# A change to a kernel

A Trainium2 kernel in raw Bass. Each change is traced through the code before it is run; then its result is given, and at the end why.

## The inputs

From the reference program:

~~~python
D_MODEL = 1024
BATCH = 1
SEQ = 512
DEPTH = 2
D_MIX = D_MODEL
D_CONV = D_MIX // 4
D_LRU = D_MIX // 4
D_ATTN = D_MIX // 2
CONV_KERNEL = 31
LRU_HEADS = 4
LRU_HEAD_DIM = D_LRU // LRU_HEADS
LRU_CONV = 4
LRU_C = 8.0
HEAD_DIM = 64
N_Q_HEADS = D_ATTN // HEAD_DIM
N_KV_HEADS = 2
GQA_REP = N_Q_HEADS // N_KV_HEADS
KV_DIM = N_KV_HEADS * HEAD_DIM
WINDOW = 128
BLOCK = 128
REL_BUCKETS = 32
REL_MAX_DIST = 128
D_FF = 2816
ALPHA = (2.0 * DEPTH) ** 0.25
BETA = (8.0 * DEPTH) ** -0.25
LN_EPS = 1e-5
D_IN = 2 * D_CONV + 2 * D_LRU + D_ATTN + 2 * KV_DIM
DEPTH_2 = 1
CTX_LEN = 256
GRID_W = 64
CHUNK = 128
ROWS_PER_CHUNK = CHUNK // GRID_W
EPS = 1e-6
SSD_HEAD_DIM = 64
SSD_HEADS = D_MODEL // SSD_HEAD_DIM
SSD_WIDTH = SSD_HEADS * SSD_HEAD_DIM
SSD_GROUPS = 4
SSD_STATE = 128
SSD_CONV = 3
DT_MIN = 0.001
DT_MAX = 0.1
GN = SSD_GROUPS * SSD_STATE
N_XBC = SSD_WIDTH + 2 * GN
N_SCAN = N_XBC + 2 * SSD_HEADS
MLP_WIDTH = D_MODEL
MLP_GROUP_DIM = 128
N_EXPERTS = 16
def setup_inputs(seed=0):
    out = dict(first_inputs(seed))
    for name, value in second_inputs(seed + 1).items():
        if name != "x":
            out[name + "_2"] = value
    return out
def setup_inputs(seed=0):
    import zlib
    import numpy as np
    out = dict(_drawn_inputs(seed))
    spreads = {}
    factors = {'lru_bx': 8.0, 'attn_sinks': 6.59, 'c_ctx_2': 2.76, 'd_skip_2': 8.0}
    for name, (base, spread) in spreads.items():
        noise = np.random.default_rng([zlib.crc32(name.encode()), seed]).standard_normal(out[name].shape)
        drawn = base * np.exp(spread * noise) if base else spread * noise
        out[name] = __import__('jax').numpy.asarray(drawn.astype(out[name].dtype))
    for name, factor in factors.items():
        out[name] = (out[name] * factor).astype(out[name].dtype)
    return out
~~~

## The kernel

This version passes the check below. Parts that the changes do not touch are left out, as marked.

~~~python
import concourse.bass as bass
from concourse import mybir
from contextlib import ExitStack
import numpy as np
def first_block_program(nc, d, mem):
    f32 = mybir.dt.float32
    ALU, ACT, AX = mybir.AluOpType, mybir.ActivationFunctionType, mybir.AxisListType
    ALPHA = (2.0 * 2) ** 0.25
    L, KT, FT, T = 2, 8, 22, 512
    HEADS, WIN = 8, 128
    SLOTS, HT, HK = 4, T // 2, FT // 2
    ctx = ExitStack()
    with ctx:
        arena, psum, scratch = mem["arena"], mem["psum"], mem["scratch"]
        cursor = [0]
        def place(*shape):
            size = int(np.prod(shape))
            v = arena[:, cursor[0]:cursor[0] + size]
            cursor[0] += size
            assert cursor[0] <= mem["size"], cursor[0]
            if len(shape) == 2:
                return v.rearrange("p (a b) -> p a b", b=shape[1])
            if len(shape) == 3:
                return v.rearrange("p (a b c) -> p a b c", b=shape[1], c=shape[2])
            return v
        def sem(name):
            return mem["sem"](name)
        xT = place(KT, T)
        ident = place(128)
        mod = place(49, 2)
        params2 = place(160)
        rT = place(KT, T)
        ring = [place(2048) for _ in range(SLOTS)]
        wsum_at = cursor[0]
# ... lines 35 to 42 left out
        lam_y, lam_z, lam_q, lam_s = place(L, 2), place(L, 2), place(L, 2), place(L, 2)
        sinks = place(L * HEADS)
        gate_w = place(4, 128)
# ... lines 46 to 58 stand in the diff
        blocks = [place(5, HT) for _ in range(2)]
        end = cursor[0]
        cursor[0] = hid_at
# ... lines 62 to 66 left out
        r_gate, i_gate, decay, mult = (place(2, T) for _ in range(4))
# ... lines 68 to 73 left out
        cursor[0] = max(cursor[0], end)
# ... lines 75 to 88 left out
        def w_blocks(slot, n):
            return ring[slot][:, 0:n * 512].rearrange("p (d k f c) -> p d k f c", d=2, f=2, c=128)
# ... lines 91 to 95 left out
        def col(c):
            return cur[:, c:c + 1]
        x_in, rows_in, more_rows, oh_in, sink_in, e_out, band_in = map(sem, (
# ... lines 99 to 106 stand in the diff
        unit_done, x_ready, silu_done = sem("unit_done"), sem("x_ready"), sem("silu_done")
        sums_ready, xs_ready, hid_ready, first_ready, r_ready = map(sem, (
            "sums_ready", "xs_ready", "hid_ready", "first_ready", "r_ready"))
        cur_ready = sem("cur_ready")
        acc_ready, centre_done, diff_ready, sq_ready, delta_done, delta_sq, var_done, small_var, std_ready = map(
            sem, ("acc_ready", "centre_done", "diff_ready", "sq_ready", "delta_done", "delta_sq",
                  "var_done", "small_var", "std_ready"))
        rstd_small, rstd_done, norm_ready = map(sem, ("rstd_small", "rstd_done", "norm_ready"))
        gw_ready, gw_used, xc_ready, gate_mm, gates_ready, decay_ready, m2_ready, mult_ready = map(
            sem, ("gw_ready", "gw_used", "xc_ready", "gate_mm", "gates_ready", "decay_ready",
                  "m2_ready", "mult_ready"))
        conv_ready, cmean_done, cdiff, csq, cvar_done, cstd, cnorm, y_act, y_dve = map(sem, (
            "conv_ready", "cmean_done", "cdiff", "csq", "cvar_done", "cstd", "cnorm", "y_act",
            "y_dve"))
        s_done, s_used, max_ready, exp_ready, prob_ready, tr_done, pt_ready, o_done, o_used = map(
            sem, ("s_done", "s_used", "max_ready", "exp_ready", "prob_ready", "tr_done",
                  "pt_ready", "o_done", "o_used"))
        UP, OUT = HK, 14
# ... lines 125 to 134 left out
        def landed(g):
            return 16 * sum(loads_of(h) for h in range(g % SLOTS, g + 1, SLOTS))
        NORM_ORDER = (0, 4, 1, 5, 2, 6, 3, 7)
        NORM_AT = (0, 4, 0, 4, 4, 0)
        def set_at(f, m):
            return 4 * ((m + (f == 2)) % 2)
# ... lines 141 to 145 left out
        def _(sp):
            sp.dma_start(x_tok, d["x"][0].rearrange("(t p) n -> p t n", p=128)).then_inc(x_in, 16)
# ... lines 148 to 155 stand in the diff
                to = w_blocks(slot, 4).rearrange("p d k f c -> p (d k) f c")
                for half in range(2):
                    cols = bass.ds((i + half * UP) * 128, 128)
                    sp.dma_start(to[:, :, half, :], tiles(d[name][l, s, :, cols])).then_inc(w_ready[slot], 16)
            def first_loads():
# ... lines 161 to 173 stand in the diff
                    first_loads()
                else:
                    pair(0, at, at, True)
                    pair(1, at + 2, at + 2, True)
                with sp.Fori(1, UP // 2) as i:
                    for p in range(2):
                        pair(i * 2 + p, i * 4 + (at + 2 * p), at + 2 * p, True)
                if f == 0:
                    sp.wait_ge(e_out, 16)
                    sp.dma_start(band, bass.AP(scratch.tensor, scratch.offset + WIN - 1,
# ... lines 184 to 190 stand in the diff
                    sp.wait_ge(unit_done, g - SLOTS + 1)
                    to = w_blocks(g % SLOTS, n).rearrange("p d k f c -> p d k (f c)")
                    for half in range(2):
                        r = (half * HK + k0) * 128
# ... lines 195 to 200 stand in the diff
                    sp.wait_ge(gw_used, l)
                sp.wait_ge(consts, 1)
# ... lines 203 to 207 left out
                for n, (kind, t) in enumerate(MIX):
                    g = mix_at(l) + n
                    slot = g % SLOTS
                    sp.wait_ge(unit_done, g - SLOTS + 1)
                    to = ring[slot][:, 0:KT * 128].rearrange("p (k c) -> p k c", c=128)
                    if kind == "q":
                        for h in range(2):
                            c = 1024 + 64 * (t + 4 * h)
                            sp.dma_start(to[:, :, 64 * h:64 * h + 64], tiles(d["w_in"][l, :, c:c + 64]))\
                              .then_inc(w_ready[slot], 16)
                    else:
                        c = COLS[kind] + 128 * t
                        for h in range(2):
                            sp.dma_start(to[:, 4 * h:4 * h + 4, :],
                                         tiles(d["w_in"][l, 512 * h:512 * h + 512, c:c + 128]))\
                              .then_inc(w_ready[slot], 16)
                for i in range(KT):
                    g = mix_at(l) + OUT + i
                    slot = g % SLOTS
                    sp.wait_ge(unit_done, g - SLOTS + 1)
                    to = ring[slot][:, 0:KT * 128].rearrange("p (k c) -> p k c", c=128)
                    cols = slice(i * 128, i * 128 + 128)
                    sp.dma_start(to[:, 0:4, :], tiles(d["w_out"][l, 0:512, cols])).then_inc(w_ready[slot], 16)
                    for h in range(2):
                        src = d["w_out"][l, 512 + 256 * h:768 + 256 * h, cols]
                        sp.dma_start(to[64 * h:64 * h + 64, 4:8, :],
                                     src.rearrange("(j p) c -> p j c", p=64)).then_inc(w_ready[slot], 16)
                ffn_loads(2 * l + 1)
        @block.gpsimd
        def _(pool):
            pool.memset(gate_w, 0.0)
            pool.memset(onesD, 1.0 / 1024)
            pool.memset(ones256, 1.0 / 256)
            pool.memset(ones768, 1.0 / 768)
# ... lines 242 to 249 stand in the diff
                pool.memset(row_of[32 * g:32 * g + 1, g, :], 1.0)
            pool.drain()
            pool.affine_select(out=ident, in_=ident, compare_op=ALU.not_equal, fill=1.0, base=0,
                               pattern=[[-1, 128]], channel_multiplier=1)
            pool.drain()
            pool.sem_inc(consts, 1)
# ... lines 256 to 271 left out
            for name, n in (("c_2", 8), ("c_ctx_2", 8), ("ada_b_2", 48), ("norm1_w_2", 8), ("norm2_w_2", 8),
                            ("conv_b_2", 16), ("ssd_norm_w_2", 8), ("final_norm_w_2", 8)):
                v = d[name] if len(d[name].shape) == 1 else d[name][0]
                pool.dma_start(rows[at:at + n, 4, :], v.rearrange("(k p) -> k p", p=128)).then_inc(more_rows, 16)
# ... lines 276 to 291 stand in the diff
                        pool.wait_ge(bank_free[0], l * 11 + 7 + i + 1)
                        pool.wait_ge(bank_free[1], l * 11 + 7 + i + 1)
# ... lines 294 to 297 left out
                    else:
                        for k in (2 * i, 2 * i + 1):
                            pool.drain()
                            last = pool.tensor_tensor(acc, acc, rT[:, k, :], ALU.add)
# ... lines 302 to 310 stand in the diff
            pe.sem_inc(set_free[0], 1)
            pe.wait_ge(consts, 1)
            pe.wait_ge(x_in, 16)
            for j, k in enumerate(NORM_ORDER):
                if j >= 2:
                    pe.wait_ge(x_ready, j - 1)
                for t in range(4):
                    mm = pe.transpose(bank(6 + j % 2)[:, t * 128:(t + 1) * 128],
                                      x_tok[:, t, k * 128:(k + 1) * 128], ident)
# ... lines 320 to 322 left out
            for l in range(L):
                pe.transpose(psum[:, 4, l * 132:l * 132 + 70], rows[0:70, 2 * l, :], ident[0:70, 0:70])
                mm = pe.transpose(psum[:, 4, l * 132 + 70:l * 132 + 132], rows[0:62, 2 * l + 1, :],
                                  ident[0:62, 0:62])
            pe.transpose(psum[:, 4, 264:376], rows[0:112, 4, :], ident[0:112, 0:112])
# ... lines 328 to 338 left out
            def norm_stats(n):
# ... lines 340 to 361 left out
                for g in range(4):
                    mm = pe.matmul(psum[:, at + 3, g * 128:g * 128 + 128], row_of[:, g, :], rstd,
# ... lines 364 to 374 stand in the diff
                        (1, HT, wv[:, 1, k, 1, :], T4), (2, 0, sv[:, 0, k, :], T1),
                        (2, HT, wv[:, 0, k, 1, :], T3))
                for b, c, w, x in left:
# ... lines 378 to 384 stand in the diff
                    if k_waits:
                        pe.wait_ge(xs_ready, f * 4 + k + 1)
# ... lines 387 to 394 stand in the diff
                at = ffn_at(f)
                def pair(i, slot, u):
# ... lines 397 to 404 stand in the diff
                pair(UP - 1, at + 2 * UP - 2, 2 * UP - 2)
                for u in range(DOWN):
                    g = at + 2 * UP + u
                    q, (k0, n) = u // 4, PARTS[u % 4]
# ... lines 409 to 425 stand in the diff
                    pe.wait_ge(s_used, l * 4 + n)
                if n == 2:
# ... lines 428 to 461 left out
            def mixer(l):
                def unit(n):
                    kind, _ = MIX[n]
                    side, g = n % 2, mix_at(l) + n
                    pe.wait_ge(w_ready[g % SLOTS], landed(g))
# ... lines 467 to 480 left out
                    mm.then_inc(unit_done, 1)
# ... lines 482 to 515 left out
                pe.sem_inc(gw_used, 1)
                for i in range(KT):
                    side, g = i % 2, mix_at(l) + OUT + i
                    pe.wait_ge(w_ready[g % SLOTS], landed(g))
# ... lines 520 to 529 left out
                    mm.then_inc(unit_done, 1)
# ... lines 531 to 536 left out
        def _(act):
# ... lines 538 to 556 left out
            act.wait_ge(consts, 1)
            act.activation(junk, eps_ln, ACT.Silu)
            for j, k in enumerate(NORM_ORDER):
# ... lines 560 to 567 stand in the diff
            act.dma_start(scratch, erow[0:HEADS, :].unsqueeze(1).to_broadcast([HEADS, 128, 3 * WIN]))\
               .then_inc(e_out, 16)
            act.wait_ge(consts, 1)
# ... lines 571 to 574 left out
                       .then_inc(sq_ready, 1)
            def norm(n, g):
                act.wait_ge(diff_ready, n * 4 + 4)
# ... lines 578 to 583 stand in the diff
                for j, k in enumerate(NORM_ORDER):
                    act.wait_ge(norm_ready, n * KT + j + 1)
                    act.activation(xT[:, k, :], rT[:, k, :], ACT.Identity, bias=col(LNB + g + k),
                                   scale=col(LNG + g + k)).then_inc(x_ready, 1)
            def ffn(f):
                at = ffn_at(f)
                def first_product(m, g, b0):
                    act.wait_ge(unit_done, g + 1)
                    act.copy(blocks[m][:, 4, :], psum[:, b0, 0:HT]).then_inc(first_ready, 1)
                def pair(i, g):
                    first_product(0, g, set_at(f, 0))
                    act.wait_ge(set_free[0], i + (f * 13 + 2))
                    act.activation(blocks[0][:, 0:4, :], blocks[0][:, 0:4, :], ACT.Silu).then_inc(silu_done, 1)
                    first_product(1, g + 1, set_at(f, 1))
                with act.Fori(0, UP) as i:
                    pair(i, i * 2 + at)
                n = f // 2 * 3 + f % 2 * 2
                act.activation(junk, eps_ln, ACT.Sqrt)
# ... lines 602 to 607 stand in the diff
                act.wait_ge(max_ready, l * 4 + n + 1)
                first = 0 if n else WIN
                for h in range(HEADS):
# ... lines 611 to 614 left out
            def copies(l, n):
                for r in range(4):
# ... lines 617 to 619 left out
                    act.copy(probT[:, 2 * r:2 * r + 2, first:, :], src[:, :, first:, :])\
                       .then_inc(pt_ready, 1)
                act.wait_ge(o_done, l * 4 + n + 1)
                act.copy(yT[:, 4:8, n * 128:(n + 1) * 128],
                         psum[:, n % 2, :].rearrange("p (j q) -> p j q", q=128)).then_inc(o_used, 1)
            def mixer(l):
                def put(n):
                    kind, t = MIX[n]
                    act.wait_ge(unit_done, mix_at(l) + n + 1)
# ... lines 629 to 651 left out
                for t in range(2):
                    last = act.activation(i_gate[:, t, :], bank(6 + t), ACT.Sigmoid, bias=col(BX + t))
                last.then_inc(gates_ready, 1)
                act.drain()
                for t in range(2):
                    act.activation(decay[:, t, :], r_gate[:, t, :], ACT.Exp, scale=col(C8 + t))
                    last = act.activation(mult[:, t, :], r_gate[:, t, :], ACT.Tanh, scale=col(NC8 + t))
                last.then_inc(decay_ready, 1)
# ... lines 660 to 682 left out
        def _(dve):
# ... lines 684 to 699 left out
            def norm(n, f):
# ... lines 701 to 718 left out
                for k in range(4):
# ... lines 720 to 723 left out
                        minus_delta(k + 2)
                    if f is not None and k:
# ... lines 726 to 739 stand in the diff
                    dve.wait_ge(unit_done, done)
                wv, sv = w_blocks(slot, n), w_sums(side, n)
# ... lines 742 to 748 left out
            def first_sums(f, u):
                g = ffn_at(f) + u
                sums(u, g % SLOTS, 4, landed(g), g - 1 if f == 2 else None)
            def collect(m, ready, b0):
                ps = psum[:, b0:b0 + 4, :].rearrange("p b (h t) -> p (b h) t", h=2)
                out = blocks[m]
                dve.wait_ge(first_ready, ready)
                dve.tensor_tensor(out[:, 0:5:4, :], out[:, 4:5, :].to_broadcast([128, 2, HT]), ps[:, 1:3, :],
                                  ALU.add)
                dve.drain()
                dve.tensor_tensor(out[:, 1:4:2, :], out[:, 4:5, :].to_broadcast([128, 2, HT]), ps[:, 4:6, :],
# ... lines 760 to 762 left out
                dve.tensor_tensor(out[:, 2:4, :], out[:, 3:4, :].to_broadcast([128, 2, HT]), ps[:, 3:5, :],
                                  ALU.add).then_inc(set_free[m], 1)
            def ffn(f):
                at = ffn_at(f)
                def pair(i, slot, g, loaded, last):
                    for m in range(2):
                        if last:
                            n = at + 2 * UP + m
# ... lines 771 to 781 stand in the diff
                    four = hid[:, B11:B11 + 4, h, :].rearrange("p b o t -> p b (o t)")
                    dve.tensor_tensor(four, blocks[0][:, 0:4, :], blocks[1][:, 0:4, :], ALU.mult)
# ... lines 784 to 791 left out
                with dve.Fori(0, UP // 2) as i:
# ... lines 793 to 796 left out
                pair(UP - 1, at + 2 * UP - 2, at + 2 * UP - 2, None, True)
                n = f // 2 * 3 + f % 2 * 2
                for u in range(DOWN):
                    g, q = at + 2 * UP + u, u // 4
                    if u + 2 < DOWN:
                        sums(u % 2, (g + 2) % SLOTS, PARTS[(u + 2) % 4][1], landed(g + 2), g + 1)
                    elif f == 1 and u + 2 == DOWN:
# ... lines 804 to 815 stand in the diff
                        dve.scalar_tensor_tensor(
                            out=rT[:, 2 * q:2 * q + 2, :].rearrange("p a b -> p (a b)"), in0=two,
# ... lines 818 to 820 left out
            def scores(l, n):
# ... lines 822 to 827 left out
                dve.tensor_reduce(mx[:, b, :], p, AX.X, ALU.max)
# ... lines 829 to 843 left out
            def taps(out, pad, n, w, bias):
                for c in range(n):
                    for t in range(2):
                        src = pad[:, t, c:c + T]
                        if c == 0:
                            last = dve.tensor_scalar(out[:, t, :], src, col(w + t), col(bias + t),
                                                     ALU.mult, ALU.add)
                        else:
                            last = dve.scalar_tensor_tensor(out=out[:, t, :], in0=src,
# ... lines 853 to 858 left out
            def mixer(l):
# ... lines 860 to 873 left out
                def recurrent_in(t):
                    n = 10 + t
                    dve.wait_ge(unit_done, mix_at(l) + n + 1)
# ... lines 877 to 915 left out
                for i in range(KT):
                    dve.wait_ge(unit_done, mix_at(l) + OUT + i + 1)
# ... lines 918 to 929 left out
            dve.tensor_copy(params2, psum[:, 4, 264:424]).then_inc(par2_ok, 1)
# ... lines 931 to 937 left out
            dve.sem_inc(set_free[1], 1)
# ... lines 939 to 960 left out
            dve.scalar_tensor_tensor(out=lam_s, in0=lam, scalar=0.0, in1=lam_s, op0=ALU.min,
                                     op1=ALU.subtract)
# ... lines 963 to 971 stand in the diff
                ffn(2 * l)
                mixer(l)
                ffn(2 * l + 1)
def second_mixer_program(nc, d, mem):
    f32 = mybir.dt.float32
    ALU, ACT, AX = mybir.AluOpType, mybir.ActivationFunctionType, mybir.AxisListType
    KT, T, C = 8, 512, 256
    NT, NC, CH = 4, 2, 128
# ... lines 980 to 983 left out
    with ctx:
        arena, psum = mem["arena"], mem["psum"]
        cursor = [0]
        def place(*shape):
            size = int(np.prod(shape))
            v = arena[:, cursor[0]:cursor[0] + size]
            cursor[0] += size
            assert cursor[0] <= mem["size"], cursor[0]
            if len(shape) == 2:
                return v.rearrange("p (a b) -> p a b", b=shape[1])
            if len(shape) == 3:
                return v.rearrange("p (a b c) -> p a b c", b=shape[1], c=shape[2])
            return v
        def sem(name):
            return mem["sem"]("m_" + name)
        res = place(KT, T)
        ident = place(128)
        mod = place(49, 2)[:, 1:, :]
# ... lines 1002 to 1035 left out
        before = arena[:, scan_at:scan_at + 4096]
# ... lines 1037 to 1056 left out
        HT = T // 2
# ... lines 1058 to 1081 left out
        s = {n: sem(n) for n in names}
        w_ready = [sem("w_ready0"), sem("w_ready1")]
        bank_free = [sem("bank_free0"), sem("bank_free1")]
        unit_done = s["unit_done"]
# ... lines 1086 to 1090 left out
        joint_in = [sem("joint_in0"), sem("joint_in1"), sem("joint_in2")]
# ... lines 1092 to 1095 left out
        def _(sp):
            def slot_free(pair, side):
                sp.wait_ge(unit_done, 2 * pair + side + 1)
            def tiles(w):
                return w.rearrange("(k p) c -> p k c", p=128)
# ... lines 1101 to 1120 left out
            sp.dma_start(w_dt, tiles(d["w_in_2"][0, :, 2048:2080])).then_inc(s["wdt_in"], 16)
# ... lines 1122 to 1143 left out
            def joint_load(u, name, c0):
                if u:
                    sp.wait_ge(unit_done, JOINT + u)
# ... lines 1147 to 1163 left out
        def _(pool):
# ... lines 1165 to 1171 left out
            pool.sem_inc(s["ones_ok"], 1)
# ... lines 1173 to 1175 left out
            pool.sem_inc(s["pads_ok"], 1)
# ... lines 1177 to 1189 left out
            pool.sem_inc(s["consts"], 1)
# ... lines 1191 to 1204 left out
        def _(pe):
            pe.sem_inc(unit_done, 2)
            pe.sem_inc(bank_free[0], 1)
            pe.sem_inc(bank_free[1], 1)
# ... lines 1209 to 1237 left out
            def units(pair0, n, x, width):
                with pe.Fori(0, n) as i:
                    for side in range(2):
# ... lines 1241 to 1244 left out
                        mm.then_inc(unit_done, 1)
# ... lines 1246 to 1263 left out
            def unit(m, x, ready=None):
# ... lines 1265 to 1271 left out
                mm.then_inc(unit_done, 1)
# ... lines 1273 to 1317 left out
            pe.wait_ge(s["consts"], 1)
# ... lines 1319 to 1357 left out
            def v_half(j):
# ... lines 1359 to 1373 left out
                mm.then_inc(unit_done if half else s["vh_done"], 1)
# ... lines 1375 to 1417 left out
            def joint_unit(u, x, x_sum):
                m = u % 2
                wv, sv, b0 = w_blocks(u), wsum[m], 4 * m
# ... lines 1421 to 1436 left out
                mm.then_inc(unit_done, 1)
# ... lines 1438 to 1453 left out
        def _(act):
# ... lines 1455 to 1459 left out
            def scan_units(pair0, n, pad, width, dst, tile0=0):
                act.wait_ge(s["pads_ok"], 1)
                with act.Fori(0, n) as i:
                    for side in range(2):
                        act.wait_ge(unit_done, (i + pair0) * 2 + side + 3)
                        act.copy(pad[:, side, 1:1 + width], psum[:, side, 0:width]).then_inc(bank_free[side], 1)
# ... lines 1466 to 1478 left out
            def token_copies(n, round0):
                for r in range(3 * n):
# ... lines 1481 to 1483 left out
                    act.copy(to, bank(6 + r % 2)).then_inc(s["tr_used"], 1)
# ... lines 1485 to 1515 left out
            def u_out(m, k):
                act.wait_ge(unit_done, m + 3)
# ... lines 1518 to 1520 left out
            def decay_matrices(n):
# ... lines 1522 to 1528 left out
                for way, m, ready in ((1, db, "fb_ready"), (0, df, "ff_ready")):
                    for h in range(4):
                        at = H * way + 4 * g + h
                        last = act.activation(m[:, b, h, :], m[:, b, h, :], ACT.Exp,
                                              bias=nacum[:, c, at:at + 1])
                    last.then_inc(s[ready], 1)
            decay_matrices(0)
            for n in range(NT * G):
                if n + 1 < NT * G:
                    decay_matrices(n + 1)
                if n < 8:
                    at, half = n // 2, n % 2
                    if half:
                        act.wait_ge(unit_done, VP * 2 + at + 3)
# ... lines 1543 to 1549 left out
                if n == 8:
                    act.drain()
                    act.sem_inc(s["v_gelu"], 1)
            act.wait_ge(s["ws_tr"], 1)
            for r in range(2):
                last = act.copy(ws_T[:, 4 * r:4 * r + 4, :].rearrange("p a b -> p (a b)"), bank(2 + r))
            last.then_inc(s["ws_ok"], 1)
            act.wait_ge(s["v_mean"], 1)
            for t in range(NT):
                if t:
                    act.drain()
                last = act.activation(sq_v, v_tok[:, t, :], ACT.Square, accum_out=v_var[:, t:t + 1])
# ... lines 1562 to 1567 left out
            for n in range(8):
                act.wait_ge(unit_done, ZP * 2 + n + 3)
                if n >= 2:
                    act.wait_ge(s["z_ok"], n - 1)
                act.activation(z_s[:, n % 2, :], bank(n % 2), ACT.Silu).then_inc(bank_free[n % 2], 1)
# ... lines 1573 to 1577 left out
            for u in range(20):
                act.wait_ge(unit_done, JOINT + u + 3)
                act.copy(blocks[u % 4][:, 4, :], psum[:, 4 * (u % 2), 0:HT]).then_inc(s["first_ok"], 1)
# ... lines 1581 to 1585 left out
        def _(dve):
# ... lines 1587 to 1601 left out
            dve.sem_inc(s["rootl_ok"], 1)
# ... lines 1603 to 1606 left out
            dve.sem_inc(s["zero_ok"], 1)
# ... lines 1608 to 1637 left out
            def scan_units(pair0, n, pad, width, tile0=0):
                with dve.Fori(0, n) as i:
                    for side in range(2):
# ... lines 1641 to 1644 left out
                        for c in (1, 2):
                            dve.drain()
                            last = dve.scalar_tensor_tensor(out=o, in0=pad[:, side, c:c + width], scalar=w[c],
                                                            in1=o, op0=ALU.mult, op1=ALU.add)
                        last.then_inc(s["conv_done"], 1)
# ... lines 1650 to 1670 left out
            def pass_state(k):
# ... lines 1672 to 1677 left out
                b0 = st_banks(k)[0]
# ... lines 1679 to 1685 left out
            dve.sem_inc(s["rootc_ok"], 1)
# ... lines 1687 to 1692 left out
            dve.sem_inc(s["dt_part_ok"], 1)
# ... lines 1694 to 1704 left out
            dve.wait_ge(s["consts"], 1)
# ... lines 1706 to 1723 left out
            def masked(n):
# ... lines 1725 to 1728 left out
                for m, at, mask in ((df, 2 + 3 * b, mask_f), (db, 3 + 3 * b, mask_b)):
                    last = dve.tensor_tensor(m[:, b, :, :], psum[:, at, :].rearrange("p (h i) -> p h i", i=CH),
                                             mask.unsqueeze(1).to_broadcast([128, 4, CH]), ALU.add)
                last.then_inc(s["tm_ready"], 1)
# ... lines 1733 to 1744 left out
            def skip(n):
# ... lines 1746 to 1748 left out
                for t in range(2):
                    k = 2 * g + t
                    last = dve.scalar_tensor_tensor(out=y[:, k, chunk], in0=xbc[:, k, chunk],
# ... lines 1752 to 1754 left out
                last.then_inc(s["y_used"], 1)
# ... lines 1756 to 1768 left out
            for t in range(NT):
                last = dve.tensor_scalar(v_tok[:, t, :], v_tok[:, t, :], v_sum[:, t:t + 1], None, ALU.subtract)
            last.then_inc(s["v_mean"], 1)
# ... lines 1772 to 1798 left out
            def weight_sums(u):
                side = u % 2
                dve.wait_ge(joint_in[(u + 2) % 3], u // 3 * 32 + 32)
                if u >= 2:
                    dve.wait_ge(unit_done, JOINT + u + 1)
# ... lines 1804 to 1852 left out
            for u in range(20):
# ... lines 1854 to 1870 left out
                elif u % 4 >= 2:
# ... lines 1872 to 1876 left out
                    if u % 4 == 3:
                        other = blocks[2][:, 0:4, :].rearrange("p b t -> p (b t)")
# ... lines 1879 to 1887 left out
def experts_program(nc, d, mem):
    f32 = mybir.dt.float32
    ALU, ACT, AX = mybir.AluOpType, mybir.ActivationFunctionType, mybir.AxisListType
    KT, T, NT, E, CAP, D = 8, 512, 4, 16, 64, 1024
    PAIRS, SLOTS = E // 2, 12
    ctx = ExitStack()
    with ctx:
        arena, psum = mem["arena"], mem["psum"]
        cursor = [0]
        def place(*shape):
            size = int(np.prod(shape))
            v = arena[:, cursor[0]:cursor[0] + size]
            cursor[0] += size
            assert cursor[0] <= mem["size"], cursor[0]
            if len(shape) == 2:
                return v.rearrange("p (a b) -> p a b", b=shape[1])
            if len(shape) == 3:
                return v.rearrange("p (a b c) -> p a b c", b=shape[1], c=shape[2])
            return v
        res = place(KT, T)
        ident = place(128)
        mod = place(49, 2)[:, 1:, :]
# ... lines 1910 to 1947 left out
        s = {n: mem["sem"]("e_" + n) for n in (
# ... lines 1949 to 1953 left out
        w_ready = [mem["sem"](f"e_w_ready{i}") for i in range(SLOTS)]
        block = ctx.enter_context(nc.Block())
        @block.sync
        def _(sp):
# ... lines 1958 to 1963 left out
            with sp.Fori(0, PAIRS) as q:
                for u in range(3 * KT):
# ... lines 1966 to 1968 left out
                    sp.dma_start(ring[u % SLOTS], src.rearrange("e p c -> p e c"))\
                      .then_inc(w_ready[u % SLOTS], 16)
# ... lines 1971 to 1975 left out
        def _(pool):
# ... lines 1977 to 1981 left out
            pool.sem_inc(s["consts"], 1)
        @block.tensor
        def _(pe):
            pe.sem_inc(s["unit_used"], SLOTS)
            pe.sem_inc(s["y_free"], 1)
            pe.wait_ge(s["consts"], 1)
# ... lines 1988 to 2017 left out
            pe.transpose(psum[:, 1, 0:128], root, ident).then_inc(s["root_tr"], 1)
# ... lines 2019 to 2057 left out
            def pair(q, first, more):
                pe.wait_ge(s["xg_act"], q + 1)
                pe.wait_ge(s["xg_dve"], q + 1)
                for u in range(2 * KT):
                    pe.wait_ge(w_ready[u % SLOTS], q * 32 + (u // SLOTS) * 16 + 16)
# ... lines 2063 to 2103 left out
        def _(act):
# ... lines 2105 to 2130 left out
            def gathered():
                for k in range(4):
                    last = act.activation(xg[:, k, :], psum[:, 4, k * 128:(k + 1) * 128], ACT.Identity,
# ... lines 2134 to 2165 left out
        def _(dve):
# ... lines 2167 to 2225 left out
            for e0, e1 in ((0, 2), (2, E)):
                for t in range(NT):
                    last = dve.tensor_tensor(one_hot[:, t, e0 * CAP:e1 * CAP].rearrange("p (e c) -> p e c", c=CAP),
# ... lines 2229 to 2234 left out
            def gathered():
                for k in range(4, KT):
                    last = dve.tensor_scalar(xg[:, k, :], psum[:, 5, (k - 4) * 128:(k - 3) * 128],
# ... lines 2238 to 2302 left out
def build(nc, d):
    f32 = mybir.dt.float32
    size = 53000
    scratch = nc.dram_tensor("band_scratch", (8, 128, 384), f32, kind="Internal").ap()
    d["res_scratch"] = nc.dram_tensor("residual_scratch", (128, 8, 512), f32, kind="Internal").ap()
    with ExitStack() as ctx:
        mem = {"arena": ctx.enter_context(nc.sbuf_tensor("arena", [128, size], f32)),
               "psum": ctx.enter_context(nc.psum_tensor("psum", [128, 8, 512], f32)),
               "scratch": scratch, "size": size}
        for program in (first_block_program, second_mixer_program, experts_program):
            sems = []
            def sem(name):
                sems.append(nc.alloc_semaphore(name))
                return sems[-1]
            mem["sem"] = sem
# ... lines 2318 to 2334 left out
~~~

## The check

Each version is built for the chip and then run in the instruction-level simulator with its race detector on. The run must end, and the outputs must be finite and agree with the reference within bounds. A version can fail by a data race, a semaphore race, a deadlock, NaN or inf, wrong values, a read of memory that it has not written, or a refusal by the build. The simulator fills memory that was never written with NaN and refuses most reads of bytes that still belong to an earlier tile.

## Change 1, to the kernel above

~~~diff
--- before.py
+++ after.py
@@ -46,13 +46,12 @@
         band = place(HEADS, 2 * WIN)
         acc = place(T)
         junk = place(1)
+        ada_part = arena[:, cursor[0]:cursor[0] + 256]
         dsq, vstd, rstd = place(128), place(128), place(128)
         eps_ln, eps_conv = place(1), place(1)
-        silu_c = place(2, KT)
-        ada_slot = place(KT, 128)
-        ada_prod = place(2, KT, 128)
-        ada_acc = place(2, 128)
-        ones_col = place(1)
+        silu_c = place(KT, 32)
+        ada_slot = place(KT, 256)
+        ada_rows = place(4, 256)
         mx, nmx, esink, esum, rsum = (place(2, HEADS) for _ in range(5))
         hid_at = cursor[0]
         hid = place(7, HK, HT)
@@ -99,8 +98,8 @@
             "x_in", "rows_in", "more_rows", "oh_in", "sink_in", "e_out", "band_in"))
         consts, x_tr, par_tr, par_ok, e_mm, e_ok, y_exp, y_in, lam_ok = map(sem, (
             "consts", "x_tr", "par_tr", "par_ok", "e_mm", "e_ok", "y_exp", "y_in", "lam_ok"))
-        ada_in, ada_prods, ada_ready, silu_ok, par2_ok = map(sem, (
-            "ada_in", "ada_prods", "ada_ready", "silu_ok", "par2_ok"))
+        ada_in, ada_mm, ada_out, ada_rows_in, ada_tr, silu_ok, par2_ok = map(sem, (
+            "ada_in", "ada_mm", "ada_out", "ada_rows_in", "ada_tr", "silu_ok", "par2_ok"))
         w_ready = [sem(f"w_ready{i}") for i in range(SLOTS)]
         bank_free = [sem("bank_free0"), sem("bank_free1")]
         set_free = [sem("set_free0"), sem("set_free1")]
@@ -148,8 +147,14 @@
             def tiles(w):
                 return w.rearrange("(k p) c -> p k c", p=128)
             def ada_load(a):
-                sp.wait_ge(ada_prods, a + 1)
-                sp.dma_start(ada_slot, tiles(d["ada_w_2"][0, :, bass.ds(a * 128, 128)])).then_inc(ada_in, 16)
+                if a:
+                    sp.wait_ge(ada_mm, a)
+                sp.dma_start(ada_slot, tiles(d["ada_w_2"][0, :, a * 256:a * 256 + 256])).then_inc(ada_in, 16)
+            def ada_send(a):
+                sp.wait_ge(ada_out, a + 1)
+                for g in range(4):
+                    sp.dma_start(ada_rows[2 * a:2 * a + 2, g, :], ada_part[32 * g:32 * g + 2, :])\
+                      .then_inc(ada_rows_in, 16)
             def up_load(l, s, name, i, g, slot, waits):
                 if waits:
                     sp.wait_ge(unit_done, g - SLOTS + 1)
@@ -161,13 +166,10 @@
                 for i in range(2):
                     up_load(0, 0, "ffn_w_gate", i, 2 * i, 2 * i, False)
                     up_load(0, 0, "ffn_w_up", i, 2 * i + 1, 2 * i + 1, False)
-                    if i == 0:
-                        ada_load(0)
-                ada_load(1)
+                ada_load(0)
             def ffn_loads(f):
                 l, s, at = f // 2, f % 2, ffn_at(f)
                 def pair(i, g, slot, waits):
-                    ada_load(i + f * 12)
                     up_load(l, s, "ffn_w_gate", i, g, slot % SLOTS, waits)
                     up_load(l, s, "ffn_w_up", i, g + 1, (slot + 1) % SLOTS, waits)
                 if f == 0:
@@ -184,7 +186,6 @@
                                                [[3 * WIN - 1, 128], [128 * 3 * WIN, HEADS], [1, 2 * WIN]]))\
                       .then_inc(band_in, 16)
                 pair(UP - 1, at + 2 * UP - 2, at + 2 * UP - 2, True)
-                ada_load(f * 12 + UP)
                 for u in range(DOWN):
                     g = at + 2 * UP + u
                     q, (k0, n) = u // 4, PARTS[u % 4]
@@ -195,6 +196,11 @@
                         sp.dma_start(to[:, half, :, :],
                                      tiles(d["ffn_w_down"][l, s, r:r + n * 128, q * 256:q * 256 + 256]))\
                           .then_inc(w_ready[g % SLOTS], 16)
+                    if u >= 4 and u % 2 == 0:
+                        a = 6 * f + (u - 4) // 2
+                        if a + 1 < 24:
+                            ada_load(a + 1)
+                        ada_send(a)
             for l in range(L):
                 ffn_loads(2 * l)
                 if l:
@@ -242,8 +248,7 @@
             pool.memset(eps_ln, 1e-5 / ALPHA ** 2)
             pool.memset(row_of, 0.0)
             pool.memset(eps_conv, 1e-5)
-            pool.memset(ones_col, 1.0)
-            pool.memset(ada_acc, 0.0)
+            pool.memset(silu_c, 0.0)
             pool.memset(ident, 0.0)
             pool.drain()
             for g in range(4):
@@ -276,16 +281,6 @@
                 at += n
             pool.dma_start(rows[0:48, 5, :], d["conv_w_2"][0].rearrange("s (k p) -> (s k) p", p=128))\
               .then_inc(more_rows, 16)
-            pool.sem_inc(ada_prods, 1)
-            pool.wait_ge(silu_ok, 1)
-            def ada_products(a):
-                pool.wait_ge(ada_in, a * 16 + 16)
-                pool.wait_ge(ada_ready, a + 1)
-                for w in range(2):
-                    last = pool.tensor_tensor(ada_prod[:, w, :, :], ada_slot,
-                                              silu_c[:, w, :].unsqueeze(2).to_broadcast([128, KT, 128]),
-                                              ALU.mult)
-                last.then_inc(ada_prods, 1)
             def sum_tiles(l, n):
                 for i in range(3):
                     if n == 1:
@@ -302,9 +297,6 @@
                 last.then_inc(acc_ready, 1)
             for l in range(L):
                 for n in range(3):
-                    if n != 1:
-                        with pool.Fori(0, UP + 1) as i:
-                            ada_products(i + (2 * l + n // 2) * 12)
                     sum_tiles(l, n)
         @block.tensor
         def _(pe):
@@ -364,11 +356,26 @@
                                    start=True, stop=True)
                 mm.then_inc(rstd_done, 1)
                 keep_clock(2 if n % 3 == 1 else 4 - at, (1, 7, 7)[n % 3])
-            def ada_column(a, b0):
-                pe.wait_ge(ada_ready, a + 2)
-                for w in range(2):
-                    pe.matmul(psum[:, b0 + 3, HT + w:HT + w + 1], ada_acc[:, w, :], ones_col,
-                              start=False, stop=True, skip_group_check=True)
+            def ada_chunk(f, j):
+                a, q = 6 * f + j, j // 2
+                b = set_at(f, (q + 1) % 2) + j % 2
+                pe.wait_ge(ada_in, 16 * a + 16)
+                if a == 0:
+                    pe.wait_ge(silu_ok, 1)
+                pe.wait_ge(set_free[(q + 1) % 2], f * 13 + UP + (q + 1) // 2 + 1)
+                for h in range(2):
+                    for g in range(4):
+                        mm = pe.matmul(psum[32 * g:32 * g + 32, b, 0:256], silu_c[:, 4 * h + g, :],
+                                       ada_slot[:, 4 * h + g, :], start=(h == 0), stop=(h == 1))
+                mm.then_inc(ada_mm, 1)
+            def ada_columns():
+                pe.wait_ge(ada_rows_in, 64 * 24)
+                for h in range(2):
+                    for g in range(4):
+                        mm = pe.matmul(psum[:, set_at(3, 0) + 1, 48 * h:48 * h + 48],
+                                       ada_rows[0:48, g, h * 128:h * 128 + 128], ident[0:48, 0:48],
+                                       start=(g == 0), stop=(g == 3))
+                mm.then_inc(ada_tr, 1)
             def products(b0, wv, sv, k, right, first, last):
                 left = ((0, 0, wv[:, 0, k, 0, :], B11), (0, HT, wv[:, 1, k, 0, :], B21),
                         (3, 0, sv[:, 2, k, :], B22), (1, 0, sv[:, 1, k, :], T2),
@@ -378,7 +385,7 @@
                     mm = pe.matmul(psum[:, b0 + b, c:c + HT], w, right(x), start=(first and c == 0),
                                    stop=last, skip_group_check=True)
                 return mm
-            def up_unit(f, m, slot, k_waits, column):
+            def up_unit(f, m, slot, k_waits):
                 b0 = set_at(f, m)
                 wv, sv = w_blocks(slot, 4), w_sums(m, 4)
                 for k in range(4):
@@ -387,8 +394,6 @@
                     right = {B11: xT[:, k, 0:HT], B21: xT[:, k + 4, 0:HT], B22: xT[:, k + 4, HT:],
                              T1: x_sum[:, 0, k, 0, :], T3: x_sum[:, 0, k, 1, :],
                              T2: x_sum[:, 1, k, 0, :], T4: x_sum[:, 1, k, 1, :]}
-                    if k == 3 and column is not None:
-                        ada_column(column, b0)
                     mm = products(b0, wv, sv, k, right.get, k == 0, k == 3)
                 mm.then_inc(unit_done, 1)
             def ffn(f):
@@ -397,8 +402,7 @@
                     for m in range(2):
                         pe.wait_ge(sums_ready, u + (f * FFN_U + m + 1))
                         pe.wait_ge(set_free[m], i + (f * 13 + 1))
-                        up_unit(f, m, (slot + m) % SLOTS, slot == at and m == 0,
-                                i + f * 12 if m else None)
+                        up_unit(f, m, (slot + m) % SLOTS, slot == at and m == 0)
                 with pe.Fori(0, UP // 2) as i:
                     for p in range(2):
                         pair(i * 2 + p, at + 2 * p, i * 4 + 2 * p)
@@ -409,17 +413,21 @@
                     pe.wait_ge(sums_ready, f * FFN_U + 2 * UP + u + 1)
                     if u % 4 == 0:
                         pe.wait_ge(set_free[q % 2], f * 13 + UP + q // 2 + 1)
+                        if q:
+                            pe.wait_ge(ada_out, 6 * f + 2 * q)
                     if u == 13:
                         norm_centre(f // 2 * 3 + f % 2 * 2)
                     wv, sv = w_blocks(g % SLOTS, n), w_sums(u % 2, n)
                     for k in range(n):
                         if q == 0:
                             pe.wait_ge(hid_ready, f * HK + k0 + k + 1)
-                        if q == 1 and k0 + k == HK - 1:
-                            ada_column(f * 12 + UP, set_at(f, 1))
                         mm = products(set_at(f, q % 2), wv, sv, k, lambda b: hid[:, b, k0 + k, :],
                                       k0 + k == 0, k0 + k == HK - 1)
                     mm.then_inc(unit_done, 1)
+                    if u % 2 == 0 and u < 12:
+                        ada_chunk(f, u // 2)
+                    if u == 14 and f == 3:
+                        ada_columns()
                 norm_stats(f // 2 * 3 + f % 2 * 2)
             def scores(l, n):
                 if n:
@@ -560,8 +568,8 @@
                 act.wait_ge(x_tr, j + 1)
                 act.copy(xT[:, k, :], bank(6 + j % 2)).then_inc(x_ready, 1)
             act.wait_ge(par2_ok, 1)
-            act.activation(silu_c.rearrange("p w k -> p (w k)"), params2[:, 0:16], ACT.Silu)\
-               .then_inc(silu_ok, 1)
+            act.activation(silu_c[:, :, 0:2].rearrange("p k w -> p w k"),
+                           params2[:, 0:16].rearrange("p (w k) -> p w k", w=2), ACT.Silu).then_inc(silu_ok, 1)
             act.wait_ge(y_in, 1)
             act.activation(lam_y, lam_y, ACT.Exp).then_inc(y_exp, 1)
             act.wait_ge(e_ok, 1)
@@ -578,6 +586,7 @@
                 for k in (6, 7):
                     act.activation(xT[:, k, :], rT[:, k, :], ACT.Square).then_inc(sq_ready, 1)
                 act.wait_ge(delta_done, n * 2 + 2)
+                act.wait_ge(ada_rows_in, 64 * (6, 6, 12, 18, 18, 24)[n])
                 act.activation(dsq, psum[:, NORM_AT[n] + 3, 0:128], ACT.Square).then_inc(delta_sq, 1)
                 act.wait_ge(small_var, n + 1)
                 act.activation(vstd, vstd, ACT.Sqrt, bias=eps_ln).then_inc(std_ready, 1)
@@ -602,6 +611,13 @@
                 for q in range(4):
                     if q == 3:
                         early_squares(n)
+                    else:
+                        for j in (2 * q, 2 * q + 1):
+                            a, b = 6 * f + j, set_at(f, (q + 1) % 2) + j % 2
+                            act.wait_ge(ada_mm, a + 1)
+                            if a:
+                                act.wait_ge(ada_rows_in, 64 * a)
+                            act.copy(ada_part, psum[:, b, 0:256]).then_inc(ada_out, 1)
                     first_product(q % 2, at + 2 * UP + 4 * q + 3, set_at(f, q % 2))
                 norm(n, f % 2 * 16)
             def exps(l, n):
@@ -726,14 +742,12 @@
                         x_sums(k - 1, n * KT + 8 + 2 * k)
                 if f is not None:
                     x_sums(3, n * KT + 16)
-            def put_modulation(a, b):
-                dve.tensor_tensor(mod[:, bass.ds(a + 1, 1), :].rearrange("p a b -> p (a b)"),
-                                  psum[:, b, HT:HT + 2],
-                                  params2[:, bass.ds(a + 16, 1)].to_broadcast([128, 2]), ALU.add)
-            def ada_reduce(a):
-                dve.wait_ge(ada_prods, a + 2)
-                dve.tensor_reduce(ada_acc, ada_prod.rearrange("p w k c -> p w c k"), AX.X, ALU.add)\
-                   .then_inc(ada_ready, 1)
+            def put_modulation(b):
+                dve.wait_ge(ada_tr, 1)
+                dve.tensor_tensor(mod[:, 1:49, :].rearrange("p (c h) w -> p c w h", h=2),
+                                  psum[:, b, 0:96].rearrange("p (h c w) -> p c w h", w=2, h=2),
+                                  params2[:, 16:64].rearrange("p (c h) -> p c h", h=2).unsqueeze(2)
+                                  .to_broadcast([128, 24, 2, 2]), ALU.add)
             def sums(side, slot, n, loaded, done):
                 dve.wait_ge(w_ready[slot], loaded)
                 if done is not None:
@@ -771,11 +785,7 @@
                             sums(m, n % SLOTS, PARTS[m][1], landed(n), g + (m + 1))
                         else:
                             sums(m, (slot + 2 + m) % SLOTS, 4, loaded[m], g + (m + 1))
-                        if m:
-                            put_modulation(i + f * 12, set_at(f, 1) + 3)
                         collect(m, i * 2 + (f * 26 + m + 1), set_at(f, m))
-                        if m == 0:
-                            ada_reduce(i + f * 12)
                     dve.drain()
                     dve.wait_ge(silu_done, i + (f * UP + 1))
                     h = bass.ds(i, 1)
@@ -804,12 +814,9 @@
                         first_sums(f + 1, 0)
                     if u == 12:
                         early_diffs(n)
-                    if u == 4:
-                        ada_reduce(f * 12 + UP)
+                    if u == 14 and f == 3:
+                        put_modulation(set_at(f, 0) + 1)
                     if u % 4 == 3:
-                        if q == 1:
-                            dve.wait_ge(unit_done, g + 1)
-                            put_modulation(f * 12 + UP, set_at(f, 1) + 3)
                         collect(q % 2, f * 26 + 2 * UP + q + 1, set_at(f, q % 2))
                         dve.drain()
                         two = blocks[q % 2][:, 0:4, :].rearrange("p b t -> p (b t)")
@@ -963,9 +970,7 @@
             dve.drain()
             dve.tensor_scalar(pv[:, :, C8:C8 + 2], lam_s, 8.0, None, ALU.mult)
             dve.tensor_scalar(pv[:, :, NC8:NC8 + 2], lam_s, -8.0, None, ALU.mult)
-            dve.wait_ge(consts, 1)
-            dve.drain()
-            dve.sem_inc(ada_ready, 1)
+            dve.drain()
             for l in range(L):
                 dve.wait_ge(x_ready, l * 24 + 8)
                 dve.tensor_copy(cur, params[:, l * CL:(l + 1) * CL]).then_inc(cur_ready, 1)
~~~

### Trace

1. Hunks, in order.
- Placement: `ada_part` is an alias of 256 words at the cursor. `silu_c` becomes (8,32), `ada_slot` (8,256), `ada_rows` (4,256). `ada_prod`, `ada_acc` and `ones_col` go.
- Semaphores: `ada_mm`, `ada_out`, `ada_rows_in`, `ada_tr` replace `ada_prods`, `ada_ready`.
- SP: `ada_load` fetches 256 columns, `ada_send` issues four row DMAs. The calls move from the pair loop to down units u = 4, 6, ..., 14.
- Pool: memset of `silu_c`. The ada products and their waits are removed.
- PE: `ada_chunk` and `ada_columns` replace `ada_column`; there is a new wait on `ada_out` at q > 0.
- ACT: strided Silu output, a `ada_rows_in` wait in `norm`, and copies from PSUM into `ada_part` for q = 0..2.
- DVE: one `put_modulation` at f = 3, u = 14. The reduces, the `consts` wait and the `ada_ready` increment are removed.

2. Space. Old: 16+1024+2048+256+1 = 3345 words. New: 256+2048+1024 = 3328 words. The arena use shrinks by 17 words, so the cursor assertion holds.

3. Alias. `ada_part` covers the 256 words taken next by `dsq` (128) and `vstd` (128); `rstd` is outside. Can a send still read it when `norm` writes `dsq`? ACT waits `64 * (6, 6, 12, 18, 18, 24)[n]`. With n = 0,2,3,5 for f = 0..3, the chunks sent by then are 6, 12, 18, 24, and mixers n = 1, 4 repeat 6 and 18. All match. The printed writer of `dsq` sits behind that wait. The DVE writer of `vstd` is left out; the names `delta_sq`, then `small_var`, put it after `dsq`. In the other direction, ACT reaches the next block's copy only after `norm_ready`, which follows the use of `rstd`.

4. Initial contents. `pool.memset(silu_c, 0.0)` precedes the drain and `consts`. ACT has `act.wait_ge(consts, 1)` before it writes columns 0:2, and PE waits for `silu_ok` at a = 0. The 30 zero columns are therefore defined. Four matmuls with M = 32 write partitions 0-127 of bank b, so `act.copy(ada_part, psum[:, b, 0:256])` reads only written PSUM.

5. Accumulation in a chunk. h = 0 starts quadrants g = 0..3; h = 1 adds. Does the start for g = 1 clear g = 0? The Trainium skill's PSUM page makes the zero region bank × written quadrants, and each output is exactly one quadrant. No bits of another group are cleared. The operands are K = 128, M = 32, N = 256 at output partitions 0/32/64/96, the column tile positions the TensorE page allows.

6. Banks of a chunk, f = 0. j = 0,1 (q = 0) use set 1, banks 4,5; j = 2,3 use banks 0,1; j = 4,5 use banks 4,5. Waits: j = 0 needs `set_free[1]` ≥ 12 = initial 1 + 11 up collects. j = 2 needs `set_free[0]` ≥ 13, which includes collect q = 0. j = 4 needs `set_free[1]` ≥ 13, which includes collect q = 1. For f = 2 the banks swap through `set_at`, with the same m. Before q = 1, 2, 3 PE waits `ada_out` ≥ 6f+2, +4, +6, so the copies have finished before products overwrite the banks. The start matmuls of `products` then clear each bank afresh.

7. Cycle hunt, f = 0. Chunk 0 follows unit 0 and needs load 0, issued in `first_loads`. Chunk 1 follows unit 2 and needs load 1, issued at SP u = 4 after unit 0 and `ada_mm` 1. SP `ada_send(0)` needs copy 0, which needs only chunk 0. Copy 1 needs `ada_rows_in` 64, which send 0 gives. PE u = 4 needs `ada_out` 2 and weight load 4, which was issued before the SP wait. Chunk 2 needs load 2 (SP u = 6, unit 2, `ada_mm` 2) and collect q = 0, which needs ACT's `first_product` after copies 0 and 1. No cycle.

8. Middle and last. Chunk 3 (u = 6) needs load 3 at SP u = 8, which needs unit 4 and `ada_mm` 3. Unit 4 increments before chunk 2. PE u = 8 needs copy 3, which needs send 2 at SP u = 8, after load 3: reachable. Chunk 5 (u = 10) needs load 5 at SP u = 12, gated by unit 8 and send 3. PE u = 12 needs copy 5, which needs send 4 at SP u = 12; the weights for 12 are already issued. Send 5 at SP u = 14 needs unit 10 only. At f = 3, `a + 1 < 24` skips load 24, and send 23 gives 1536 = 64*24. DVE waits `ada_tr` at u = 14, having already produced the sums for 14 and 15 at u = 12 and 13, so PE can reach `ada_columns`. No deadlock.

9. Shared DMA semaphores. The DMA page warns of two DMAs in flight on one semaphore. Load a+1 waits `ada_mm` a+1, behind PE's wait for load a. The four sends of chunk a+1 follow `ada_out`, whose copy waited for 64(a+1). Each threshold is the full count of everything issued, so no partial fill can meet it. `ada_slot` is rewritten only after the chunk's last matmul, which completes in program order.

10. Values. `ada_rows[2a+w, g, h*128+p]` holds the partial sum over k = g, g+4. The identity matmuls over g sum these into column 48h+2a+w. The output view maps (c,w,h) to mod index 1+2c+h; the PSUM view to 48h+2c+w; the bias view to 16+2c+h. They agree, with 24 column chunks of 256 making 6144. The h = 1 start clears bits only after h = 0 is complete. `put_modulation` takes one PSUM tensor input, as VectorE requires. Its operands have three free dimensions, within the "3-D patterns" of tensor_tensor if partition is counted apart.

11. Bank of the columns: `set_at(3,0)+1` = 1. Has collect q = 2 finished reading it? DVE does that collect and a `drain` at u = 11, then sums for 14 at u = 12, and PE's u = 14 waits for those sums. Closed. Could `norm_centre` (u = 13) or `norm_stats` use bank 1 unordered with the DVE read? n = 5 has base 0. Printed uses are bank at+3 and `keep_clock(4 - at, ...)`, bank 4. The centre and variance banks are left out, so this stays open without printed evidence of a conflict.

12. Removed waits. DVE no longer waits `consts` in the printed tail, but it waits `x_ready` from ACT, which waited `consts` first. Pool drops the `silu_ok`, `ada_in` and `ada_ready` waits, which guarded only removed products. The waits of `sum_tiles` for n != 1 are partly left out; its rT producers, not the ada waits, must order it. The remaining `dve.drain()` still follows the `pv` writes.

13. Weighing. No printed line gives a fault. The riskiest access is the use of bank 1 at f = 3, closed before it by the sums wait at u = 14 and open after it only through omitted norm lines. The alias with `dsq`/`vstd` is closed by the table of `ada_rows_in` counts. The forecast is a pass, with a race in bank 1 as the main alternative.

Verdict before the run: it passes the check (chance of passing: 75 in 100).

### Result

The version passed the check. It also gave the right result on a Trainium2 chip.

## Why change 1 passed

A near version failed with a data race:

~~~text
PsumBankConflict: PSUM bank conflict (core 0): Activation READ(psum) and the earlier PE WRITE(psum) both use PSUM bank 3, partitions 0-31, and nothing orders them: the earlier instruction is PE instruction #673 and engine Activation is only synchronized with PE instructions through #670.
Prior Instruction I-1278 :  PE Matmult out=[dt.float32@psum_set+1536:[[4096, 128], [1, 256]]] in=[dt.float32@arena_set+39565:[[53000, 128], [1, 256]], dt.float32@arena_set+17666:[[53000, 128], [1, 128]]] start_tensor_calc=False stop_tensor_calc=False tile_size=(128, 128) tile_position=(0, 0) 
[cut]
~~~

From that version to this one (the hunks that bear on the fault; 3 others are left out):

~~~diff
--- before.py
+++ after.py
@@ -359,18 +359,13 @@
             def ada_chunk(f, j):
                 a, q = 6 * f + j, j // 2
-                other = j % 2
-                b = set_at(f, (q + other) % 2) + 3
+                b = set_at(f, (q + 1) % 2) + j % 2
                 pe.wait_ge(ada_in, 16 * a + 16)
                 if a == 0:
                     pe.wait_ge(silu_ok, 1)
-                else:
-                    pe.wait_ge(ada_out, a)
-                if other:
-                    pe.wait_ge(set_free[(q + 1) % 2], f * 13 + UP + (q + 1) // 2 + 1)
+                pe.wait_ge(set_free[(q + 1) % 2], f * 13 + UP + (q + 1) // 2 + 1)
                 for h in range(2):
                     for g in range(4):
-                        mm = pe.matmul(psum[32 * g:32 * g + 32, b, HT:], silu_c[:, 4 * h + g, :],
-                                       ada_slot[:, 4 * h + g, :], start=(h == 0 and other == 1), stop=(h == 1),
-                                       skip_group_check=True)
+                        mm = pe.matmul(psum[32 * g:32 * g + 32, b, 0:256], silu_c[:, 4 * h + g, :],
+                                       ada_slot[:, 4 * h + g, :], start=(h == 0), stop=(h == 1))
                 mm.then_inc(ada_mm, 1)
             def ada_columns():
@@ -419,4 +414,6 @@
                     if u % 4 == 0:
                         pe.wait_ge(set_free[q % 2], f * 13 + UP + q // 2 + 1)
+                        if q:
+                            pe.wait_ge(ada_out, 6 * f + 2 * q)
                     if u == 13:
                         norm_centre(f // 2 * 3 + f % 2 * 2)
@@ -427,9 +424,9 @@
                         mm = products(set_at(f, q % 2), wv, sv, k, lambda b: hid[:, b, k0 + k, :],
                                       k0 + k == 0, k0 + k == HK - 1)
-                        if k == 0 and u % 2 == 0 and u < 12:
-                            ada_chunk(f, u // 2)
-                        if k == 0 and u == 14 and f == 3:
-                            ada_columns()
                     mm.then_inc(unit_done, 1)
+                    if u % 2 == 0 and u < 12:
+                        ada_chunk(f, u // 2)
+                    if u == 14 and f == 3:
+                        ada_columns()
                 norm_stats(f // 2 * 3 + f % 2 * 2)
             def scores(l, n):
@@ -617,9 +614,9 @@
                     else:
                         for j in (2 * q, 2 * q + 1):
-                            a, b = 6 * f + j, set_at(f, (q + j) % 2) + 3
+                            a, b = 6 * f + j, set_at(f, (q + 1) % 2) + j % 2
                             act.wait_ge(ada_mm, a + 1)
                             if a:
                                 act.wait_ge(ada_rows_in, 64 * a)
-                            act.copy(ada_part, psum[:, b, HT:]).then_inc(ada_out, 1)
+                            act.copy(ada_part, psum[:, b, 0:256]).then_inc(ada_out, 1)
                     first_product(q % 2, at + 2 * UP + 4 * q + 3, set_at(f, q % 2))
                 norm(n, f % 2 * 16)
~~~

The easiest break is a PSUM bank shared by ScalarE's read of an ada chunk and the next TensorE writes. The near version placed a chunk with even `j` in `set_at(f, q % 2) + 3`, column `HT:`. That is the set being accumulated, and the chunk was issued after `k == 0`. The `products` calls for later `k` wrote `psum[:, b0 + 3, 0:HT]` while `act.copy(ada_part, psum[:, b, HT:])` read the other half.

The message names bank 3. The PE output starts at 1536 = 3*512 with 256 columns in a 128x128 tile, and Activation is synchronized only through PE #670, not #673. Likely this is chunk 0 at f = 0. Disjoint columns do not help: the message's rule, and the Trainium skill's PSUM page, go by bank and 32-partition quadrant.

This version puts both chunks in the idle set, `set_at(f, (q + 1) % 2) + j % 2`, and issues them after the unit. Current products stay in the other four banks. The two chunks use different banks, so copy j can overlap chunk j+1. The `set_free` wait orders a chunk after the last collect of that set. `pe.wait_ge(ada_out, 6 * f + 2 * q)` orders the next q's products after both copies: `ada_out` 2, 4, 6 at f = 0.

The trace in hindsight. The forecast was right. Step 6 decided it, with the `set_free` thresholds 12, 13, 13 and the `ada_out` wait; steps 7 and 8 carry the deadlock argument.

Step 8 is false in "Send 5 at SP u = 14 needs unit 10 only": at f = 0 `ada_load(6)` first waits `ada_mm` 6 and `ada_send(5)` waits `ada_out` 6, so chunk 5 and copy 5 are needed too. Both are reachable, since load 5 and send 4 were issued at SP u = 12.

Step 11 left bank 1 open against omitted norm lines; the simulator pass found no conflict there, and the chip run gave the right result. Step 3 (order of the `vstd` write) and step 12 (`sum_tiles` waits) also rested on left-out lines.

To carry over. When a small matmul result is fitted into a PSUM bank between accumulation steps, check every later TensorE write to that bank and quadrant against the engine that reads the result, even at disjoint columns, and find the wait that orders them.
